# A change to a kernel

A Trainium2 kernel in raw Bass. Each change is traced through the code before it is run; then its result is given, and at the end why.

## The inputs

From the reference program:

~~~python
D_MODEL = 1024
BATCH = 1
SEQ = 256
DEPTH = 2
DEC_BATCH = 8
DEC_SEQ = 1
PAST_LEN = 256
PAGE_SIZE = 128
F32 = jnp.float32
EPS = 1e-6
POOL_WIDTH = D_MODEL // 4
POOL_GROUPS = 4
POOL_GROUP_WIDTH = POOL_WIDTH // POOL_GROUPS
POOL_WINDOWS = (2, 4, 8, 16)
POOL_PREV = max(POOL_WINDOWS) - 1
DIFF_HEADS = 4
DIFF_HEAD_DIM = D_MODEL // 16
DIFF_V_DIM = 2 * DIFF_HEAD_DIM
QK_WIDTH = DIFF_HEADS * 2 * DIFF_HEAD_DIM
ATTN_WIDTH = DIFF_HEADS * DIFF_V_DIM
Q_BLOCK = 128
SSM_WIDTH = D_MODEL // 4
SSM_GROUP_CH = 16
SSM_GROUPS = SSM_WIDTH // SSM_GROUP_CH
SSM_STATE = 64
DT_MIN = 0.001
DT_MAX = 0.1
IN_WIDTH = POOL_WIDTH + 2 * QK_WIDTH + ATTN_WIDTH + SSM_WIDTH
MIX_WIDTH = POOL_WIDTH + ATTN_WIDTH + SSM_WIDTH
NUM_BUCKETS = 32
MAX_EXACT = NUM_BUCKETS // 2
MAX_DISTANCE = 128
N_EXPERTS = 64
TOP_K = 8
N_EXPERT_GROUPS = 8
TOPK_GROUPS = 4
D_EXPERT = D_MODEL // 4
D_SHARED = D_EXPERT
ROUTED_SCALE = 2.5
kernel_name = 'hybrid_pool_diffattn_s5_moe_step'
~~~

The reference program's inputs, by name, type and shape:

~~~text
x_prompt: float32 [1, 256, 1024]
x_sample: float32 [8, 1, 1024]
cache_k: float32 [21, 2, 128, 4, 128]
cache_v: float32 [21, 2, 128, 4, 128]
state_pool: float32 [8, 2, 15, 256]
state_ssm_re: float32 [8, 2, 16, 64]
state_ssm_im: float32 [8, 2, 16, 64]
page_table: int32 [8, 2]
c_prompt: float32 [1, 1024]
c_sample: float32 [8, 1024]
rel_bias: float32 [32, 4]
w_ada: float32 [2, 1024, 6144]
b_ada: float32 [2, 6144]
norm1_g: float32 [2, 1024]
norm2_g: float32 [2, 1024]
final_g: float32 [1024]
w_in: float32 [2, 1024, 2048]
w_out: float32 [2, 1024, 1024]
pool_w: float32 [2, 4, 64, 64]
pool_scale: float32 [2, 256]
lam_q1: float32 [2, 64]
lam_k1: float32 [2, 64]
lam_q2: float32 [2, 64]
lam_k2: float32 [2, 64]
subln_g: float32 [2, 128]
ssm_a_re: float32 [2, 16, 64]
ssm_a_im: float32 [2, 16, 64]
ssm_log_dt: float32 [2, 16]
ssm_b_re: float32 [2, 16, 64, 16]
ssm_b_im: float32 [2, 16, 64, 16]
ssm_c_re: float32 [2, 16, 16, 64]
ssm_c_im: float32 [2, 16, 16, 64]
ssm_d: float32 [2, 256]
glu_w: float32 [2, 256, 256]
glu_b: float32 [2, 256]
router_w: float32 [2, 1024, 64]
router_bias: float32 [2, 64]
exp_w_gate: float32 [2, 64, 1024, 256]
exp_w_up: float32 [2, 64, 1024, 256]
exp_w_down: float32 [2, 64, 256, 1024]
shared_w_gate: float32 [2, 1024, 256]
shared_w_up: float32 [2, 1024, 256]
shared_w_down: float32 [2, 256, 1024]
~~~

## The kernel

This version passes the check below. Parts that the changes do not touch are left out, as marked.

~~~python
import math
import numpy as np
import concourse.bass as bass
from concourse import mybir
F32 = mybir.dt.float32
I32 = mybir.dt.int32
U32 = mybir.dt.uint32
ACT = mybir.ActivationFunctionType
ALU = mybir.AluOpType
AX = mybir.AxisListType
P = 128
D = 1024
KD = D // P
DEPTH = 2
NP_ = 256
NS = 8
T = NP_ + NS
NC = 1 + NS
EPS = 1e-6
POOL_W, HEADS, HD, VD = 256, 4, 64, 128
# ... lines 21 to 28 left out
PAST, PAGE = 256, 128
PAGES = PAST // PAGE
ROWS = NS * HEADS * 2
# ... lines 32 to 36 left out
ADA_SEGS, IN_SEGS, OUT_SEGS = 6 * D // 256, IN_W // 256, D // 256
WIDE_ADA, WIDE_IN = ADA_SEGS // 2, IN_SEGS // 2
ADA_FIRST = 4
ADA_IN = {ADA_FIRST: 5, ADA_FIRST + 1: 8, ADA_FIRST + 2: 11}
ADA_ATTN = ADA_FIRST + len(ADA_IN)
ADA_RING = ADA_ATTN + 1
ADA_LOAD = {ADA_FIRST: 1, ADA_FIRST + 1: 2, ADA_FIRST + 2: 3, ADA_FIRST + 3: 4}
WIDE_OUT = WIDE_IN + WIDE_ADA - ADA_RING
WIDE_SHARED = WIDE_OUT + 1
WIDE_FILLS = WIDE_SHARED + 1
NARROW_OUT = 2 * (ADA_RING - ADA_FIRST)
# ... lines 48 to 83 left out
K_LAM = K_BKT + PAST + 1
# ... lines 85 to 93 left out
def shape_constants():
# ... lines 95 to 106 left out
    row = np.arange(ROWS)
# ... lines 108 to 111 left out
    n = np.arange(PAST + 1)
    large = 16 + (np.log(np.maximum(n, 1).astype(np.float32) / 16) / math.log(8.0) * 16).astype(np.int32)
    bucket = np.where(n < 16, n, np.minimum(large, 31))
    c[bucket, K_BKT + PAST - n] = 1.0
# ... lines 116 to 134 left out
    def __init__(self, sem, per_layer, first=0):
        self.sem, self.per_layer, self.first = sem, per_layer, first
# ... lines 137 to 142 left out
        self.eng, self.sem, self.made = eng, sem, 0
# ... lines 144 to 151 left out
def program(nc, a, out):
# ... lines 153 to 170 left out
    mixT = sb("mixT", [P, KD, T])
# ... lines 172 to 177 left out
    oT = sb("oT", [P, HEADS, T])
    rowsP = sb("rowsP", [P, 4, 512])
    biasT = sb("biasT", [P, HEADS, NP_])
    biasS = sb("biasS", [ROWS, PAST + 1])
    scratch = sb("scratch", [P, 4224])
# ... lines 183 to 207 left out
    decS = sb("decS", [P, PAGES, ROWS])
    prodm = sb("prodm", [P, NS, HEADS, 2])
    qk = sb("qk", [P, NS, HEADS])
    aps = sb("aps", [ROWS, NS])
# ... lines 212 to 225 left out
    ps = keep(nc.psum_tensor("ps", [P, 8, 512], F32))
    skew = nc.dram_tensor("skew", (HEADS * P * BUCKET_COLS,), F32, kind="Internal").ap()
    hrows = nc.dram_tensor("hrows", (T, D), F32, kind="Internal").ap()
    yrows_k = nc.dram_tensor("yrows_k", (T * TOPK, D), F32, kind="Internal").ap()
    sgate = nc.dram_tensor("sgate", (NS, TOPK), F32, kind="Internal").ap()
    ident = cst[:, K_ID:K_ID + P]
    ones = cst[:, K_ONE:K_ONE + P]
    half = cst[:, K_HALF:K_HALF + 2]
    kspare = hT[:, :, :].rearrange("p k t -> p (k t)")[:, 0:2 * PAGES * 512].rearrange("p (j g n) -> p j g n", j=2, g=PAGES)
    kpages = [kbuf[:, 0], kbuf[:, 1], kspare[:, 0], kspare[:, 1]]
    vpages = [vbuf[:, 0], vbuf[:, 1], vbuf[:, 2], vbuf[:, 3], *kpages]
    xrows = projT[:, :, :].rearrange("p a b -> p (a b)")[:, 0:4 * D].rearrange("p (a b) -> p a b", a=4)
    skews = scratch[:, 0:HEADS * BUCKET_COLS].rearrange("p (h i) -> p h i", h=HEADS)
    modrow = scratch[:, 0:1024].rearrange("p (a b) -> p a b", a=2)
    modrow_late = placed("modrow_late", "cosT", 0, [P, 4, 512], F32)
    prod = scratch[:, 0:1024].rearrange("p (g n) -> p g n", g=PAGES)
    sbuf_s = scratch[:, 0:1024].rearrange("p (n m k) -> p n m k", n=2, m=2)
    sbuf_p = scratch[:, 1024:2048].rearrange("p (n m k) -> p n m k", n=2, m=2)
    sbuf_w = scratch[:, 2048:2560].rearrange("p (n k) -> p n k", n=2)
    sbuf_w0 = scratch[:, 2560:2816]
    sbuf_wT = scratch[:, 2816:3840].rearrange("p (n k q) -> p n k q", n=2, k=2)
    vflat = vbuf[:, :, :, :].rearrange("p a g n -> p (a g n)")
    ang = vflat[:, 0:4 * 512].rearrange("p (a j t) -> p a j t", a=4, j=2)
    osq = vflat[:, 0:HEADS * T].rearrange("p (h t) -> p h t", h=HEADS)
    od = vflat[:, 2 * HEADS * T:2 * HEADS * T + 512]
    oroot = vflat[:, HEADS * T:HEADS * T + T]
    rot = scratch[:, 0:3072].rearrange("p (a j t) -> p a j t", a=6, j=2)
    hs = scratch[:, 3072:3072 + 4 * T].rearrange("p (r j t) -> p r j t", r=2, j=2)
    yv = scratch[:, 3072:3072 + 2 * T].rearrange("p (a t) -> p a t", a=2)
    zv = scratch[:, 3072 + 2 * T:3072 + 4 * T].rearrange("p (a t) -> p a t", a=2)
    gv = yv
    bb = scratch[:, 3072:3328].rearrange("p (r k c) -> p r k c", r=2, k=SC)
    crow2 = scratch[:, 3328:3840].rearrange("p (r t n) -> p r t n", r=2, t=2)
    comb = scratch[0:ROWS, 1800:1800 + NS * HEADS]
    pe64 = scratch[0:ROWS, 1536:1536 + PAST + 1]
    selb = oT[0:NS, :, :].rearrange("p a b -> p (a b)")[:, 0:NS * P].rearrange("p (b q) -> p b q", b=NS)
    relbs = placed("relbs", "mixT", HEADS * P, [32, NS, HEADS, 2], F32)
    relbw = mixT[0:32, :, :].rearrange("p a b -> p (a b)")[:, 0:HEADS * P].rearrange("p (h q) -> p h q", h=HEADS)
    span = 2 * (PREV + NP_)
    ue, win_a, win_b = (vflat[:, 2048 + n * span:2048 + (n + 1) * span].rearrange("p (c t) -> p c t", c=2) for n in range(3))
    pooled = mixT[:, 0:2, :]
    act_sh = scratch[:, 0:2 * T].rearrange("p (f t) -> p f t", f=2)
    scT = scratch[0:NE, 2 * T:3 * T]
    PICK = 3 * T
    pick_b = scratch[:, PICK:PICK + 3 * TOPK * BLOCKS].rearrange("p (t k b) -> p t k b", t=3, k=TOPK)
    ROW = PICK + 3 * TOPK * BLOCKS
    pick_a = [scratch[:, ROW:ROW + TOPK * P].rearrange("p (k r) -> p k r", k=TOPK),
              oT[:, :, :].rearrange("p a b -> p (a b)")[:, 0:TOPK * P].rearrange("p (k r) -> p k r", k=TOPK)]
    order = placed("order", "bbT", 0, [P, 3, NE], F32)
    spare_upto = placed("spare_upto", "bbT", 3 * NE, [P, NE], F32)[:, :]
    spare_e = placed("spare_e", "bbT", 4 * NE, [P, SPARE], F32)[:, :]
    kept = scratch[:, ROW + TOPK * NE:ROW + TOPK * NE + 3 * NE].rearrange("p (t e) -> p t e", t=3)
    gate_of = scratch[:, ROW:ROW + TOPK * NE].rearrange("p (k e) -> p k e", k=TOPK)
    spare_is = scratch[:, PICK:PICK + SPARE * NE].rearrange("p (o e) -> p o e", o=SPARE)
    silu, act, actT = (scratch[:, PICK + 256 * n:PICK + 256 * n + 256].rearrange("p (n f) -> p n f", n=2) for n in range(3))
    raw_at = [("vbuf", 0), ("kbuf", 0), ("wide", 0), ("projT", 0), ("wide", 2 * SEG)]
    raw = [placed(f"raw{n}", of, first, [P, 2, SEG], F32) for n, (of, first) in enumerate(raw_at)]
    down_at = [("narrow", 0), ("mixT", 0), ("narrow", SEG), ("hT", 0)]
    dn = [placed(f"dn{n}", of, first, [P, 2, D], F32) for n, (of, first) in enumerate(down_at)]
    xg = [placed(f"xg{n}", "cosT", 512 * n, [P, 512], F32) for n in range(NX)]
    xTs = [placed(f"xTs{n}", "oT", 512 * n, [P, 4, P], F32) for n in range(2)]
    ytok = [placed(f"ytok{n}", "rowsP", 512 * n, [P, 512], F32) for n in range(NY)]
    htok = placed("htok", "projT", 0, [P, 3, D], F32)
    idx_x = placed("idx_x", "decS", 0, [P, BLOCKS], U32)
    idx_y = placed("idx_y", "stS", 0, [P, BLOCKS], U32)
    idx_w = placed("idx_w", "prodm", 0, [P, SPARE], U32)
    gk = placed("gk", "prodm", SPARE, [P, 3, TOPK], F32)
    gsel = placed("gsel", "qk", 0, [NS * TOPK, NS], F32)
    gflat = placed("gflat", "qk", NS, [NS * TOPK, 1], F32)
    shared_p = rowsP[:, :, :].rearrange("p a b -> p (a b)").rearrange("p (c t) -> p c t", c=KD)
    shared_s = i0t[:, 0]
    ysum = [placed("ysum0", "cosT", 0, [P, D], F32), placed("ysum1", "rowsP", D, [P, D], F32)]
    ysam = placed("ysam", "rowsP", 0, [NS * TOPK, D], F32)
    ypart_at = [("narrow", 0), ("narrow", SEG), ("vbuf", 0), ("vbuf", SEG), ("mixT", 0), ("hT", 0), ("kbuf", 0), ("sinT", 0)]
# ... lines 300 to 336 left out
    ada_loaded = [sig(f"ada_loaded{q}", 32) for q in range(ADA_FIRST)]
    x_part = sig("x_part", KD)
    ada_made = sig("ada_made", 12)
    ada_copied = sig("ada_copied", 12)
    ada_turned = sig("ada_turned", 12)
    ada_late = sig("ada_late", WIDE_ADA - ADA_FIRST)
# ... lines 343 to 357 left out
    dec_pv = sig("dec_pv", NS)
    scored = sig("scored", 2 * HEADS)
    biased_ready = sig("biased_ready", 2 * HEADS)
    negmax = sig("negmax", 2 * HEADS)
# ... lines 362 to 364 left out
    w_copied = sig("w_copied", 2 * HEADS)
    pv_made = sig("pv_made", HEADS)
    pv_copied = sig("pv_copied", HEADS)
# ... lines 368 to 382 left out
    gelu_ready, glu_gate = sig("ssm_scalar", 2).parts()
    pool_sample, st_ready, y_ready, ssm_mixed, dec_scored, dec_max, comb_ready, w32_ready, o_ready, o_var, o_root = \
# ... lines 385 to 449 left out
    def modrow_at(q):
        if q < ADA_FIRST:
            return modrow[:, q % 2, :]
        return rowsP[:, 2 + q % 2, :] if q in ADA_IN else modrow_late[:, q % 4, :]
# ... lines 454 to 507 left out
    def _(sp):
# ... lines 509 to 514 left out
        def wait_wide(layer, f):
            if f < 2:
                sp.wait_ge(ada_made.sem, ada_made.by(layer, (2, 4)[f]))
            elif f < WIDE_IN + 2:
# ... lines 519 to 521 left out
        def wide_fill(layer, f):
            ada, win = a["w_ada"][layer], a["w_in"][layer]
            wait_wide(layer, f)
            for j in range(2):
                w, s = (win, ORDER[4 * f + 2 * j] // 2) if f < WIDE_IN else (ada, 2 * (f - WIDE_IN + ADA_RING) + j)
# ... lines 527 to 530 left out
        def narrow_ada(layer, q):
            if q > ADA_FIRST:
                sp.wait_ge(ada_made.sem, ada_made.by(layer, q))
            elif layer == 0:
# ... lines 535 to 547 left out
        for q in range(ADA_FIRST):
            early_ada(0, q)
        for layer in range(DEPTH):
            wout = a["w_out"][layer]
            for f in range(WIDE_OUT):
# ... lines 553 to 556 left out
                for q in range(ADA_FIRST, ADA_RING):
# ... lines 558 to 572 left out
            def gate_up(n):
# ... lines 574 to 576 left out
                elif n == 1:
                    sp.wait_ge(ada_late.sem, ada_late.by(layer, WIDE_ADA - ADA_FIRST))
                    sp.wait_ge(ssm_mixed.sem, ssm_mixed.by(layer, 1))
                elif n == 2:
                    sp.wait_ge(out_first_used.sem, out_first_used.by(layer, 1))
                elif n == 3:
                    sp.wait_ge(hrows_stored.sem, hrows_stored.by(layer, 48))
                elif n == 4:
# ... lines 585 to 590 left out
            def down(n):
# ... lines 592 to 594 left out
                elif n == 1:
                    sp.wait_ge(out_made.sem, out_made.by(layer, KD))
                elif n == 2:
                    sp.wait_ge(sh_down.sem, sh_down.by(layer, KD))
                elif n == 3:
# ... lines 600 to 620 left out
            if layer + 1 < DEPTH:
                for q in range(ADA_FIRST):
# ... lines 623 to 641 left out
    def _(pool):
# ... lines 643 to 648 left out
        gp.memset(skews[:, :, PAST + 1:], NEG)
# ... lines 650 to 666 left out
        for layer in range(DEPTH):
# ... lines 668 to 674 left out
            pool.wait_ge(ada_made.sem, ada_made.by(layer, ADA_FIRST))
# ... lines 676 to 710 left out
            for n, name in enumerate(("k_prompt", "v_prompt")):
                o = out[name].rearrange("b l s h d -> b l s (h d)")
                for t in range(2):
                    store(o[0, layer, P * t:P * t + P, :], rowsP[:, 2 * n + t, :])
# ... lines 715 to 787 left out
    def _(pe):
        mm = nc.tensor.matmul
        def turn(dst, src, n):
            return nc.tensor.transpose(dst, src, ident[0:n, 0:n])
        def times_one(dst, src, n):
            return mm(dst, src, ident[0:n, 0:n], start=True, stop=True)
# ... lines 794 to 802 left out
        for h in range(HEADS):
            mm(ps[:, 4 + h, 0:PAST + 1], relbw[:, h, :], cst[0:32, K_BKT:K_BKT + PAST + 1],
# ... lines 805 to 810 left out
        mm(ps[0:ROWS, 2, 0:PAST + 1], relbs[:, :, :, :].rearrange("p a b c -> p (a b c)"),
           cst[0:32, K_BKT:K_BKT + PAST + 1], start=True, stop=True).then_inc(start_ready, 1)
        def warm(bank, n):
            for _ in range(n):
                mm(ps[:, bank, 0:NP_], ones, cst[:, 0:NP_], start=True, stop=True, skip_group_check=True)
        def sum_square(bank, parts, layer, k, done):
            pe.wait_ge(parts.sem, parts.by(layer, k + 1))
            ins = mm(ps[:, bank, 0:T], ones, hT[:, k, :], start=k == 0, stop=k == KD - 1, skip_group_check=True)
# ... lines 819 to 823 left out
        def ada(layer, q, bank):
            if q < ADA_FIRST:
                pe.wait_ge(ada_loaded[q].sem, ada_loaded[q].by(layer, 32))
                w = early_at(layer, q)
            elif q < ADA_RING:
                for j in range(2):
                    pe.wait_ge(*narrow_at(layer, 2 * (q - ADA_FIRST) + j))
                w = narrow
            else:
                f = q - ADA_RING + WIDE_IN
                pe.wait_ge(*wide_at(layer, f))
                w = wide[:, f % 2]
            seg = w.rearrange("p j (k n) -> p k j n", k=KD)
            for n in range(KD // 4):
                for g in range(4):
                    ins = mm(ps[32 * g:32 * g + 32, bank, :], condT[:, 2 * g + n, :], seg[:, 2 * g + n],
                             start=n == 0, stop=n == KD // 4 - 1, skip_group_check=True, tile_position=(0, 32 * g))
            ins.then_inc(ada_made.sem, 1)
        def ada_turn(layer, q, bank, first):
            pe.wait_ge(ada_copied.sem, ada_copied.by(layer, q + 1))
            rows_ = modrow_at(q)
            for j in range(4):
                ins = mm(ps[:, bank, first + NC * j:first + NC * j + NC], rows_[:, P * j:P * j + P], cst[:, K_SUM:K_SUM + NC],
                         start=True, stop=True)
            ins.then_inc(ada_turned.sem, 1)
        def ada_early(layer):
            for q in range(ADA_FIRST):
                if q >= 2:
                    pe.wait_ge(ada_copied.sem, ada_copied.by(layer, q - 1))
                ada(layer, q, q % 2)
                if q >= 1:
                    ada_turn(layer, q - 1, 2, 4 * NC * (q - 1))
                if (layer, q) == (0, 1):
                    turn_mid(0, 7)
            ada_turn(layer, ADA_FIRST - 1, 2, 4 * NC * (ADA_FIRST - 1))
# ... lines 859 to 875 left out
        for layer in range(DEPTH):
            def W(s, k=1):
                pe.wait_ge(s.sem, s.by(layer, k))
            warm(5, 7 if layer > 0 else 4)
            def drive(p):
                if p >= 1:
                    W(bu_used, p)
                for j in range(2):
# ... lines 884 to 886 left out
                    if j == 0:
                        for r in range(2):
                            ins = mm(ps[:, 6, NS * (2 * r + j):NS * (2 * r + j) + NS], bbT[rows_, r, c // 4, :], u[:, NP_:T],
                                     start=True, stop=True, skip_group_check=True, tile_position=(32 * (c % 4), 0))
                        ins.then_inc(bu_first.sem, 1)
                    for r in range(2):
                        mm(ps[:, 2 + j, NP_ * r:NP_ * r + NP_], bbT[rows_, r, c // 4, :], u[:, 0:NP_],
                           start=True, stop=True, skip_group_check=True, tile_position=(32 * (c % 4), 0))
                W(bu_first, p + 1)
                for r in range(2):
                    ins = mm(ps[:, 6, NS * (2 * r + j):NS * (2 * r + j) + NS], bbT[rows_, r, c // 4, :], u[:, NP_:T],
                             start=True, stop=True, skip_group_check=True, tile_position=(32 * (c % 4), 0))
                ins.then_inc(bu_made.sem, 1)
            def read_out(p):
                W(hs_ready, p + 1)
                for j in range(2):
                    c = 2 * p + j
                    cols = slice(32 * (c % 4), 32 * (c % 4) + 32)
                    for r in range(2):
                        ins = mm(ps[cols, 4 + c // 4, 0:T], cT[:, r, c // 4, cols], hs[:, r, j, :],
# ... lines 907 to 909 left out
            def mix_pool(c):
# ... lines 911 to 916 left out
                mm(ps[:, 7, 0:T], poolw[:, c, :], pooled[:, c, :], start=True, stop=True).then_inc(pool_made.sem, 1)
# ... lines 918 to 925 left out
            for i, c in enumerate(ORDER):
# ... lines 927 to 932 left out
                for k in range(KD):
                    if i == 0:
                        W(h_ready, 1 + k)
                    ins = mm(ps[:, i % 2, 0:T], w[:, k, P * (i % 2):P * (i % 2) + P], hT[:, k, :],
                             start=k == 0, stop=k == KD - 1)
                ins.then_inc(proj_made.sem, 1)
                for q in ADA_IN:
                    if i == ADA_IN[q]:
                        if q > ADA_FIRST:
                            W(ada_late, q - ADA_FIRST)
                        ada(layer, q, 5)
                    elif i == ADA_IN[q] + 1:
                        ada_turn(layer, q, 5, 0)
# ... lines 946 to 957 left out
                elif i == 2:
# ... lines 959 to 961 left out
                elif i == 4:
                    drive(1)
                elif i == 5:
# ... lines 965 to 967 left out
                elif i == 8:
                    drive(2)
                elif i == 9:
                    mix_pool(0)
                elif i == 10:
                    read_out(1)
                    mix_pool(1)
                elif i == 12:
                    drive(3)
                    W(pool_mixed, 2)
                    W(proj_copied, 12)
                    turn_rows(C_K, 0, 7)
                elif i == 13:
                    W(ada_late, len(ADA_IN))
                    read_out(2)
                    W(rows_out, 1)
                    turn_rows(C_K, 1, 7)
            W(proj_copied, PROJ)
            turn_samples(C_Q, HEADS, 0)
            W(rows_out, 2)
            turn_rows(C_V, 0, 7)
            turn_rows(C_V, 1, 1)
            read_out(3)
            W(rows_out, 3)
            turn_samples(C_K, HEADS, 0)
            W(bu_used, SC // 2)
            W(rows_out, 4)
            turn_samples(C_V, HEADS, 7)
            W(rows_out, 5)
            turn_samples(C_POOL, 2, 1)
            W(rows_out, 6)
            for c in range(2):
                ins = turn(ps[0:PREV, 0, P * c:P * c + P], projT[:, c, NP_ - PREV:NP_], P)
            ins.then_inc(rows_made.sem, 1)
            W(st_ready)
# ... lines 1003 to 1011 stand in the diff
                mm(ps[:, 2 + b % 2, :], selb[:, b, :], rowsS[:, 0:512], start=True, stop=True)\
                    .then_inc(q_spread.sem, 1)
                if b == 1:
                    W(gelu_ready)
                    for c in range(2):
# ... lines 1017 to 1029 stand in the diff
            mm(ps[0:ROWS, 6, PAST:PAST + 1], prodm[:, :, :, :].rearrange("p a b c -> p (a b c)"), ones[:, 0:1],
               start=True, stop=True).then_inc(dec_turned.sem, 1)
            def scores(n):
                h, i = n // 2, n % 2
                keys = P * (i + 1)
                if n >= 2:
                    W(biased_ready, n - 1)
                for m in range(2):
                    rows_ = slice(HD * m, HD * m + HD)
                    ins = mm(ps[:, 2 - 2 * i + m, 0:keys], projT[rows_, C_Q + h, P * i:P * i + P],
                             projT[rows_, C_K + h, 0:keys], start=True, stop=True, skip_group_check=True)
# ... lines 1041 to 1057 stand in the diff
                for g in range(PAGES):
                    ins = mm(ps[32 * j:32 * j + 32, 5, :], w32[:, g, b, :], vpages[b][:, g, :], start=b < 4 and g == 0,
                             stop=j > 0 and b >= 4 and g == PAGES - 1, skip_group_check=True, tile_position=(0, 32 * j))
                if b == NS - 1:
                    ins = mm(ps[0:32, 5, :], wself[:, :], rowsS[:, 1024:1536], start=False, stop=True, skip_group_check=True,
                             tile_position=(0, 0))
# ... lines 1064 to 1106 stand in the diff
                         skip_group_check=True, tile_position=(0, 32 * h))
            ins.then_inc(o_sums.sem, 1)
            out_order = [0, 1, 6, 7, 2, 3, 4, 5]
            def out_part(c, ks):
                s = c // 2
                w = (wide[:, WIDE_OUT % 2, 0] if s == 0 else narrow[:, (s - 1) % 2]).rearrange("p (k n) -> p k n", k=KD)
                for k in ks:
                    if c == 0 and k in out_order[4:]:
                        W(attn_mixed, k - 1)
                    ins = mm(ps[:, c % 4, 0:T], w[:, k, P * (c % 2):P * (c % 2) + P], mixT[:, k, :],
                             start=k == out_order[0], stop=k == out_order[-1])
                    if (c, k) == (2, out_order[4]):
                        ins.then_inc(out_first_used.sem, 1)
                return ins
            W(pool_mixed, 2)
            W(ssm_mixed)
            W(biased_ready, 2 * HEADS)
            for c in range(4):
                if c % 2 == 0:
                    pe.wait_ge(*(wide_at(layer, WIDE_OUT) if c == 0 else narrow_at(layer, NARROW_OUT)))
                out_part(c, out_order[:4])
                if c == 1:
                    W(o_root)
                    for h in range(HEADS):
                        mm(ps[:, 4 + h, 0:T], ones[32 * h:32 * h + 1, :], oroot[32 * h:32 * h + 1, :], start=True, stop=True,
                           skip_group_check=True, tile_position=(32 * h, 0)).then_inc(o_spread.sem, 1)
            for c in range(4):
                out_part(c, out_order[4:]).then_inc(out_made.sem, 1)
            for c in range(4, KD):
                if c % 2 == 0:
# ... lines 1137 to 1140 left out
            warm(7, 6)
            for k in range(KD):
                W(h_ready, KD + 1 + k)
                ins = mm(ps[0:NE, 5, 0:T], rw[:, k, :], hT[:, k, :], start=k == 0, stop=k == KD - 1)
# ... lines 1145 to 1162 left out
            for f in range(4):
                w = wide[:, 1, f // 2].rearrange("p (k n) -> p k n", k=KD)
                for k in range(KD):
                    ins = mm(ps[:, f, 0:T], w[:, k, P * (f % 2):P * (f % 2) + P], hT[:, k, :], start=k == 0, stop=k == KD - 1)
                if f in (1, 3):
                    ins.then_inc(sh_made.sem, 1)
                if f == 0:
                    W(chosen_ready)
                    before = cst[:, K_BEFORE:K_BEFORE + P]
                    for t in range(4):
                        dst = ps[:, 6, NE * t:NE * t + NE]
                        for u in range(min(t, 2) + 1):
                            ins = mm(dst, before if u == t else ones, chosen[:, u, :], start=u == 0, stop=u == t, skip_group_check=True)
                        if t == 3:
                            ins = mm(dst, ones[0:NS, :], chosen[0:NS, 2, :], start=False, stop=True, skip_group_check=True)
                    ins.then_inc(places_made.sem, 1)
            for t in range(3):
                n = P if t < 2 else NS
                W(picks_ready, t + 1)
                for k in range(TOPK):
                    ins = mm(ps[:, 6, 256:256 + BLOCKS], pick_a[t % 2][0:n, k, :], pick_b[0:n, t, k, :],
# ... lines 1184 to 1189 left out
            for c in range(KD):
                if c >= 3:
                    W(sh_copied, c - 2)
                for k in range(2):
                    ins = mm(ps[:, (4, 5, 7)[c % 3], 0:T], w[:, k, P * c:P * c + P], act_sh[:, k, :], start=k == 0, stop=k == 1)
# ... lines 1195 to 1202 left out
            def gate_up(n):
# ... lines 1204 to 1206 left out
                for k in range(KD):
                    for h in range(2):
                        ins = mm(ps[64 * h:64 * h + 64, 2 + n % 2, 0:256], xTs[n % 2][:, k % 4, 64 * (k // 4):64 * (k // 4) + 64],
                                 w[:, k, h], start=k == 0, stop=k == KD - 1, skip_group_check=True, tile_position=(0, 64 * h))
                ins.then_inc(gu_made.sem, 1)
            def down(n):
# ... lines 1213 to 1218 left out
                for j in range(2):
                    for h in range(2):
                        ins = mm(ps[64 * h:64 * h + 64, 5 + n % 2, :], actT[:, n % 2, 64 * j:64 * j + 64],
# ... lines 1222 to 1249 left out
            for c in range(KD):
                ins = mm(ps[:, c, NP_:T], ysam[:, P * c:P * c + P], gsel[:, :], start=True, stop=True, skip_group_check=True)
# ... lines 1252 to 1254 left out
            warm(7, 6)
# ... lines 1256 to 1273 left out
    def _(se):
        act_ = nc.scalar.activation
# ... lines 1276 to 1280 left out
        for h in range(HEADS):
            se.wait_ge(start_ready, KD + h + 1)
            act_(skews[:, h, 0:PAST + 1], ps[:, 4 + h, 0:PAST + 1], ACT.Copy).then_inc(start_copied_a, 1)
        quarter = sm[:, 0:1]
        def square(parts, done, layer):
            for k in range(KD):
                se.wait_ge(parts.sem, parts.by(layer, k + 1))
                act_(hT[:, k, :], xT[:, k, :], ACT.Square).then_inc(done.sem, 1)
        def ada_copy(layer, q, bank):
            se.wait_ge(ada_made.sem, ada_made.by(layer, q + 1))
            if q >= ADA_ATTN:
                se.wait_ge(ada_turned.sem, ada_turned.by(layer, q - 3))
            elif q >= 2:
                se.wait_ge(ada_turned.sem, ada_turned.by(layer, q - 1))
            act_(modrow_at(q), ps[:, bank, :], ACT.Copy).then_inc(ada_copied.sem, 1)
# ... lines 1296 to 1334 left out
        for q in range(ADA_FIRST):
            ada_copy(0, q, q % 2)
        sines(0, 0)
        for layer in range(DEPTH):
            def W(s, k=1):
                se.wait_ge(s.sem, s.by(layer, k))
            def ada_columns(q, bank, first):
                W(ada_turned, q + 1)
                act_(modT[:, 4 * q:4 * q + 4, :], ps[:, bank, first:first + 4 * NC].rearrange("p (a b) -> p a b", b=NC),
                     ACT.Copy).then_inc(ada_late.sem, 1)
# ... lines 1345 to 1348 left out
            rows_to = [(rowsP[:, 0, :], ps[:, 7, :]), (rowsP[:, 1, :], ps[:, 7, :]), (rowsS[:, 0:512], ps[0:NS, 0, :]),
                       (rowsP[:, 2, :], ps[:, 7, :]), (rowsP[:, 3, :], ps[:, 1, :]), (rowsS[:, 512:1024], ps[0:NS, 0, :]),
                       (rowsS[:, 1024:1536], ps[0:NS, 7, :]), (rowsS[:, 1536:1792], ps[0:NS, 1, 0:256]),
                       (poolrow[:, :], ps[0:PREV, 0, 0:256])]
            def copy_rows(n):
                W(rows_made, n + 1)
                act_(rows_to[n][0], rows_to[n][1], ACT.Copy).then_inc(rows_out.sem, 1)
            for i, c in enumerate(ORDER):
                W(proj_made, i + 1)
                act_(projT[:, c, :], ps[:, i % 2, 0:T], ACT.Copy).then_inc(proj_copied.sem, 1)
                for q in ADA_IN:
                    if i == ADA_IN[q]:
                        ada_copy(layer, q, 5)
                    elif i == ADA_IN[q] + 1:
                        ada_columns(q, 5, 0)
                if layer > 0 and i == 0:
                    sines(layer, 0)
                if i == 2:
                    sines(layer, 1)
                if i == 1:
                    W(b_turned)
                    act_(bbT[:, :, :, :].rearrange("p a b c -> p (a b c)"), ps[:, 7, :], ACT.Copy).then_inc(cb_copied.sem, 1)
                elif i == 7:
                    sines(layer, 2)
                    if layer == 0:
                        prepare_lam(0)
                elif i in (9, 10):
                    n = i - 9
                    W(pool_made, n + 1)
                    act_(mixT[:, n, :], ps[:, 7, 0:T], ACT.Copy, scale=pT[:, R_PS + n:R_PS + n + 1]).then_inc(pool_mixed.sem, 1)
                elif i == 12:
                    sines(layer, 3)
                    se.wait_ge(cache_stored, layer + 1)
                    copy_rows(0)
                elif i == 13:
                    copy_rows(1)
            for n in range(2, 9):
                copy_rows(n)
            W(st_turned)
            act_(strow[0:2 * SC, 0, :], ps[0:2 * SC, 6, 0:P], ACT.Copy)
            act_(strow[:, 1, :], ps[:, 6, P:2 * P], ACT.Copy).then_inc(st_copied.sem, 1)
            W(y_ready)
            act_(zv, yv, ACT.Gelu_apprx_tanh).then_inc(gelu_ready.sem, 1)
            W(glu_made)
            for c in range(2):
                ins = act_(gv[:, c, :], ps[:, 4 + c, 0:T], ACT.Sigmoid, bias=pT[:, R_GB + c:R_GB + c + 1])
# ... lines 1395 to 1407 stand in the diff
                for m in range(2):
                    ins = act_(sbuf_p[:, n % 2, m, 0:keys], sbuf_s[:, n % 2, m, 0:keys], ACT.Exp,
                               bias=sm[:, 12 + 2 * (n % 2) + m:13 + 2 * (n % 2) + m],
                               accum_out=sm[:, 16 + 2 * (n % 2) + m:17 + 2 * (n % 2) + m])
                ins.then_inc(probs.sem, 1)
            def turned(n):
                h, i = n // 2, n % 2
                W(w_turned, n + 1)
                if h >= 2:
                    W(pv_made, h - 1)
                act_(sbuf_wT[:, h % 2, 0:i + 1, P * i:P * i + P],
                     ps[:, 6, 0:P * (i + 1)].rearrange("p (t q) -> p t q", t=i + 1), ACT.Copy)\
# ... lines 1420 to 1446 stand in the diff
            act_(oroot, oroot, ACT.Sqrt).then_inc(o_sd.sem, 1)
            W(pool_prompt)
            for k in range(KD):
                W(out_added, k + 1)
                act_(hT[:, k, :], xT[:, k, :], ACT.Square).then_inc(squares_2.sem, 1)
            W(ssm_mixed)
            W(var_ready, 2)
            root()
            shift(layer, KD, 24)
            def copy_x(n):
                W(x_turned, n + 1)
                if n == 0:
                    W(table_made, 3)
                elif n >= 2:
                    W(gu_made, n - 1)
                act_(xTs[n % 2][:, :, :].rearrange("p k r -> p (k r)"), ps[:, n % 2, :], ACT.Copy).then_inc(x_copied.sem, 1)
            W(logits)
            act_(scT, ps[0:NE, 5, 0:T], ACT.Sigmoid).then_inc(scores_sig.sem, 1)
            for t in range(3):
                n = P if t < 2 else NS
                for g in range(2):
                    W(htok_made, 2 * t + g + 1)
                    act_(htok[0:n, t, :].rearrange("p (k q) -> p q k", k=KD)[:, 64 * g:64 * g + 64, :],
                         ps[0:n, (4, 7)[g], :].rearrange("p (q k) -> p q k", k=KD), ACT.Copy).then_inc(htok_copied.sem, 1)
            W(sh_made, 1)
            act_(act_sh[:, :, :], ps[:, 0:2, 0:T], ACT.Silu).then_inc(sh_silu.sem, 1)
            se.wait_ge(cache_stored, layer + 2)
            for c in range(KD):
                W(sh_down, c + 1)
                bank = (4, 5, 7)[c % 3]
                act_(shared_p[:, c, :], ps[:, bank, 0:NP_], ACT.Copy, scale=modT[:, 40 + c, 0:1])
                act_(shared_s[:, c, :], ps[:, bank, NP_:T], ACT.Copy).then_inc(sh_copied.sem, 1)
            copy_x(0)
            W(spare_ready)
            for n in range(NSTEP):
# ... lines 1482 to 1489 left out
                elif layer + 1 < DEPTH and n == PREP_STEP + 4:
                    prepare_more(layer + 1)
                    prepare_sin(layer + 1)
                elif layer + 1 < DEPTH and n == PREP_STEP + 9:
                    prepare_lam(layer + 1)
            if layer + 1 < DEPTH:
                for q in range(ADA_FIRST):
                    ada_copy(layer + 1, q, q % 2)
# ... lines 1498 to 1501 left out
        for t in range(3):
            n = P if t < 2 else NS
            se.wait_ge(last["turned"], t + 1)
            for g in range(2):
                act_(yrows[0:n, t, 512 * g:512 * g + 512], ps[0:n, 1 + 2 * t + g, :], ACT.Copy).then_inc(last["copied"], 1)
    @block.vector
    def _(dve):
# ... lines 1509 to 1525 left out
        chain(cp(biasS[:, :], ps[0:ROWS, 2, 0:PAST + 1]))
# ... lines 1527 to 1544 left out
        S = lambda n: sp_[:, n, :]
# ... lines 1546 to 1623 left out
        def modulate(layer):
            dve.wait_ge(ada_turned.sem, ada_turned.by(layer, ADA_FIRST))
# ... lines 1626 to 1655 left out
        for layer in range(DEPTH):
            def W(s, k=1):
                dve.wait_ge(s.sem, s.by(layer, k))
# ... lines 1659 to 1741 left out
            def biased_scores(n):
                h, i = n // 2, n % 2
                keys = P * (i + 1)
                W(scored, n + 1)
                if n >= 2:
                    W(probs, n - 1)
                s = sbuf_s[:, n % 2, :, 0:keys]
                stt(s, ps[:, 2 - 2 * i:4 - 2 * i, 0:keys], HD ** -0.5,
                    biasT[:, h, NP_ - keys:NP_].unsqueeze(1).to_broadcast([P, 2, keys]), ALU.mult, ALU.add)\
                    .then_inc(biased_ready.sem, 1)
                W(biased_ready, n + 1)
                mx = sm[:, 20 + 2 * (n % 2):22 + 2 * (n % 2)]
                chain(v.tensor_reduce(mx, s, AX.X, ALU.max))
                ts(sm[:, 12 + 2 * (n % 2):14 + 2 * (n % 2)], mx, -1.0, None, ALU.mult).then_inc(negmax.sem, 1)
# ... lines 1756 to 1758 left out
                if n >= 2:
                    W(w_turned, n - 1)
                p_ = sbuf_p[:, n % 2]
                rs = sm[:, 24:26]
                chain(v.reciprocal(rs, sm[:, 16 + 2 * (n % 2):18 + 2 * (n % 2)]))
                tt(sm[:, 26:27], rs[:, 1:2], neglam, ALU.mult)
                chain(ts(sbuf_w0[:, 0:keys], p_[:, 0, 0:keys], rs[:, 0:1], None, ALU.mult))
                stt(sbuf_w[:, n % 2, 0:keys], p_[:, 1, 0:keys], sm[:, 26:27], sbuf_w0[:, 0:keys], ALU.mult, ALU.add)\
                    .then_inc(w_ready.sem, 1)
            qs = projT[:, C_Q:C_Q + HEADS, NP_:T].rearrange("p h b -> p b h")
            ks = projT[:, C_K:C_K + HEADS, NP_:T].rearrange("p h b -> p b h")
            chain(tt(qk[:, :, :], qs, ks, ALU.mult))
            for m in range(2):
                ts(prodm[:, :, :, m], qk[:, :, :], half[:, m:m + 1], None, ALU.mult)
            for b in range(NS):
                W(q_spread, b + 1)
                dve.wait_ge(k_loaded[b % 4].sem, k_loaded[b % 4].by(layer, 32 * (b // 4 + 1)))
                for g in range(PAGES):
                    ins = tt(prod[:, g, :], ps[:, 2 + b % 2, :], kpages[b % 4][:, g, :], ALU.mult)
                ins.then_inc(dec_products.sem, 1)
                W(dec_products, b + 1)
                ins = v.tensor_reduce(decS[:, :, 8 * b:8 * b + 8], prod.rearrange("p g (a d) -> p g a d", d=HD), AX.X, ALU.add)
                if b == NS - 1:
                    ins.then_inc(dec_scored.sem, 1)
                else:
                    chain(ins)
                if b == 3:
                    W(glu_gate)
                    tt(mixT[:, 6:8, :], zv, gv, ALU.mult).then_inc(ssm_mixed.sem, 1)
            W(dec_turned)
# ... lines 1789 to 1801 stand in the diff
                for b in range(NS):
# ... lines 1803 to 1812 stand in the diff
                    ins.then_inc(o_ready.sem, 1)
            W(ada_late, 2 + HEADS)
            tt(modT[:, 16:40, :], modT[:, 16:40, :],
               pT[:, R_BADA + 16:R_BADA + 40].unsqueeze(2).to_broadcast([P, 24, NC]), ALU.add).then_inc(mod_ready.sem, 1)
            W(mod_ready, 2)
            scale_of_norm(1, 32, R_N2)
            W(o_sums)
            ts(oroot, ps[:, 4, 0:T], 1.0 / VD, EPS, ALU.mult, ALU.add).then_inc(o_var.sem, 1)
            W(o_sd)
            v.reciprocal(oroot, oroot).then_inc(o_root.sem, 1)
            W(o_ready)
            W(pv_copied, HEADS)
            for h in range(HEADS):
                W(o_spread, h + 1)
                stt(mixT[:, 2 + h, :], ps[:, 4 + h, 0:T], sm[:, 7:8], oT[:, h, :], ALU.mult, ALU.mult)\
                    .then_inc(attn_mixed.sem, 1)
            for c in range(KD):
                W(out_made, c + 1)
                g = modT[:, 16 + c, :]
                tt(sm[:, 32 + 8 * (c % 2):40 + 8 * (c % 2)], ps[:, c % 4, NP_:T], g[:, 1:NC], ALU.mult)
                chain(stt(xT[:, c, 0:NP_], ps[:, c % 4, 0:NP_], g[:, 0:1], xT[:, c, 0:NP_], ALU.mult, ALU.add))
                tt(xT[:, c, NP_:T], xT[:, c, NP_:T], sm[:, 32 + 8 * (c % 2):40 + 8 * (c % 2)], ALU.add).then_inc(out_added.sem, 1)
            W(out_added, KD)
            norm_root(lambda: W(sumsq, 2), 4, var_ready.sem, lambda: W(sd_ready, 2))
            norm_scale(scA[:, 1], modT[:, 24:32, :], h_scaled.sem)
            def activate(n):
                W(silu_ready, n + 1)
                tt(act[:, n % 2, :], silu[:, n % 2, :], ps[:, 2 + n % 2, 128:256], ALU.mult).then_inc(act_ready.sem, 1)
            def copy_y(n):
                W(down_made, n + 1)
# ... lines 1843 to 1848 left out
            W(ada_late, WIDE_ADA - ADA_FIRST)
# ... lines 1850 to 1954 left out
            for n in range(NSTEP):
# ... lines 1956 to 1968 left out
                elif layer + 1 < DEPTH and n == PREP_STEP + 3:
                    prepare_angle(layer + 1)
                elif layer + 1 < DEPTH and n == PREP_STEP + 5:
                    prepare_mid(layer + 1)
                elif layer + 1 < DEPTH and n == PREP_STEP + 7:
                    prepare_bc(layer + 1)
                elif layer + 1 < DEPTH and n == PREP_STEP + 8:
                    prepare_late(layer + 1)
                elif layer + 1 < DEPTH and n == PREP_STEP + 10:
# ... lines 1978 to 2034 left out
~~~

## The check

Each version is built for the chip and then run in the instruction-level simulator with its race detector on. The run must end, and the outputs must be finite and agree with the reference within bounds. A version can fail by a data race, a semaphore race, a deadlock, NaN or inf, wrong values, a read of memory that it has not written, or a refusal by the build. The simulator fills memory that was never written with NaN and refuses most reads of bytes that still belong to an earlier tile.

## Change 1, to the kernel above

~~~diff
--- before.py
+++ after.py
@@ -1003,9 +1003,8 @@
             turn(ps[0:2 * SC, 6, 0:P], stF[:, :, :].rearrange("p a b -> p (a b)"), P)
             turn(ps[:, 6, P:2 * P], stS[:, :, :, :].rearrange("p a b c -> p (a b c)"), P).then_inc(st_turned.sem, 1)
             for b in range(NS):
-                if b == 5:
+                if b == 6:
                     W(st_copied)
-                if b in (5, 7):
                     warm(6, 2)
                 if b >= 2:
                     W(dec_products, b - 1)
@@ -1017,13 +1016,17 @@
                         for k in range(2):
                             ins = mm(ps[:, 4 + c, 0:T], gluw[:, k, P * c:P * c + P], zv[:, k, :], start=k == 0, stop=k == 1)
                     ins.then_inc(glu_made.sem, 1)
-                elif b == 4:
+                elif b == 2:
                     W(rows_out, 9)
                     ada(layer, ADA_ATTN, 0)
-                elif b == 6:
+                elif b == 3:
                     ada(layer, ADA_ATTN + 1, 1)
-            W(glu_gate)
-            ada(layer, ADA_ATTN + 2, 5)
+                elif b == 4:
+                    W(glu_gate)
+                    ada_turn(layer, ADA_ATTN, 4, 256)
+                elif b == 5:
+                    ada(layer, ADA_ATTN + 2, 5)
+            ada(layer, ADA_ATTN + 3, 7)
             pe.wait_ge(dec_scored.sem, dec_scored.by(layer, 1))
             for g in range(PAGES):
                 times_one(ps[0:ROWS, 6, P * g:P * g + P], decS[:, g, :], P)
@@ -1041,17 +1044,18 @@
                 ins.then_inc(scored.sem, 1)
             W(dec_products, NS)
             scores(0)
-            ada_turn(layer, ADA_ATTN, 4, 256)
-            ada_turn(layer, ADA_ATTN + 1, 0, 0)
-            ada_turn(layer, ADA_ATTN + 2, 1, 0)
-            warm(7, 4)
+            W(ada_copied, ADA_ATTN + 2)
+            scores(1)
+            W(ada_late, len(ADA_IN) + 1)
+            ada_turn(layer, ADA_ATTN + 1, 4, 256)
+            ada_turn(layer, ADA_ATTN + 2, 5, 0)
             W(comb_ready)
+            W(ada_copied, ADA_ATTN + 4)
             for g in range(PAGES):
                 mm(ps[:, 7, 32 * g:32 * g + 32], pe64[:, P * g:P * g + P], comb[:, :], start=True, stop=True)
             mm(ps[0:NS, 7, 64:96], aps[:, :], comb[:, :], start=True, stop=True).then_inc(dec_weights.sem, 1)
+            W(w32_ready)
             W(ada_late, len(ADA_IN) + 3)
-            scores(1)
-            W(w32_ready)
             def decode_values(b):
                 j = b % 4
                 pe.wait_ge(v_loaded[j].sem, v_loaded[j].by(layer, 32 * (b // 4 + 1)))
@@ -1064,43 +1068,43 @@
                 ins.then_inc(dec_pv.sem, 1)
             for b in range(4):
                 decode_values(b)
-            ada(layer, ADA_ATTN + 3, 7)
+            ada(layer, WIDE_ADA - 1, 4)
+            ada_turn(layer, WIDE_ADA - 2, 7, 0)
+            def prompt_values(h):
+                W(w_copied, 2 * h + 2)
+                if h == 0:
+                    W(ada_copied, WIDE_ADA)
+                else:
+                    W(pv_copied, h)
+                mm(ps[:, 4, 0:NP_], rowsP[:, 2, P * h:P * h + P], sbuf_wT[:, h % 2, 0, :],
+                   start=True, stop=False)
+                mm(ps[:, 4, P:NP_], rowsP[:, 3, P * h:P * h + P], sbuf_wT[:, h % 2, 1, P:NP_],
+                   start=False, stop=True).then_inc(pv_made.sem, 1)
             for n in range(2 * HEADS):
                 h, i = n // 2, n % 2
                 if n + 2 < 2 * HEADS:
                     scores(n + 2)
-                if i == 0:
-                    if h >= 1:
-                        W(pv_copied, h)
-                    if ADA_ATTN + 3 + h < WIDE_ADA:
-                        ada_turn(layer, ADA_ATTN + 3 + h, 4, 256)
+                if i == 0 and h >= 1:
+                    prompt_values(h - 1)
+                if n == 2:
+                    W(ada_late, WIDE_ADA - ADA_FIRST - 1)
+                    ada_turn(layer, WIDE_ADA - 1, 7, 256)
                 if n >= 1:
                     W(w_copied, n)
-                    warm(6, 2)
                 W(w_ready, n + 1)
                 for t in range(i + 1):
                     ins = turn(ps[:, 6, P * t:P * t + P], sbuf_w[:, n % 2, P * t:P * t + P], P)
                 ins.then_inc(w_turned.sem, 1)
-                if i == 0:
-                    if ADA_ATTN + 4 + h < WIDE_ADA:
-                        ada(layer, ADA_ATTN + 4 + h, 7)
-                else:
-                    W(w_copied, n + 1)
-                    W(ada_late, min(len(ADA_IN) + 4 + h, WIDE_ADA - ADA_FIRST))
-                    mm(ps[:, 4, 0:NP_], rowsP[:, 2, P * h:P * h + P], sbuf_wT[:, h % 2, 0, :],
-                       start=True, stop=False)
-                    mm(ps[:, 4, P:NP_], rowsP[:, 3, P * h:P * h + P], sbuf_wT[:, h % 2, 1, P:NP_],
-                       start=False, stop=True).then_inc(pv_made.sem, 1)
                 if n == 1:
                     for b in range(4, NS):
                         decode_values(b)
-                elif n == 4:
+                elif n == 5:
                     pe.wait_ge(dec_o_copied.sem, dec_o_copied.by(layer, 1))
                     for k in range(HEADS):
                         ins = mm(ps[:, 5, 32 * k:32 * k + 32], od[:, P * k:P * k + P], cst[:, K_SUM:K_SUM + 32], start=True, stop=True)
                     ins.then_inc(dec_o_turned.sem, 1)
+            prompt_values(HEADS - 1)
             W(pv_copied, HEADS)
-            W(w_copied, 2 * HEADS)
             W(o_squared)
             for h in range(HEADS):
                 ins = mm(ps[32 * h:32 * h + 32, 4, 0:T], ones[:, 0:32], osq[:, h, :], start=True, stop=True,
@@ -1395,13 +1399,14 @@
             ins.then_inc(glu_gate.sem, 1)
             ada_copy(layer, ADA_ATTN, 0)
             ada_copy(layer, ADA_ATTN + 1, 1)
+            ada_columns(ADA_ATTN, 4, 256)
             ada_copy(layer, ADA_ATTN + 2, 5)
-            ada_columns(ADA_ATTN, 4, 256)
+            ada_copy(layer, ADA_ATTN + 3, 7)
             W(dec_max)
             act_(pe64[:, :], pe64[:, :], ACT.Exp, bias=sm[0:ROWS, 9:10], accum_out=sm[0:ROWS, 10:11])\
                 .then_inc(dec_exp.sem, 1)
-            ada_columns(ADA_ATTN + 1, 0, 0)
-            ada_columns(ADA_ATTN + 2, 1, 0)
+            ada_columns(ADA_ATTN + 1, 4, 256)
+            ada_columns(ADA_ATTN + 2, 5, 0)
             def exps(n):
                 keys = P * (n % 2 + 1)
                 W(negmax, n + 1)
@@ -1420,27 +1425,32 @@
                     .then_inc(w_copied.sem, 1)
             exps(0)
             exps(1)
-            ada_copy(layer, ADA_ATTN + 3, 7)
+            ada_copy(layer, WIDE_ADA - 1, 4)
+            ada_columns(WIDE_ADA - 2, 7, 0)
+            def copy_values(h):
+                W(pv_made, h + 1)
+                act_(oT[:, h, 0:NP_], ps[:, 4, 0:NP_], ACT.Copy).then_inc(pv_copied.sem, 1)
+            def square_values(h):
+                W(pv_copied, h + 1)
+                if h == 0:
+                    W(dec_pv, 4)
+                act_(osq[:, h, 0:NP_], oT[:, h, 0:NP_], ACT.Square)
             for n in range(2 * HEADS):
                 h = n // 2
-                if n >= 1 and n + 1 < 2 * HEADS:
-                    exps(n + 1)
-                if n % 2 == 0 and ADA_ATTN + 3 + h < WIDE_ADA:
-                    ada_columns(ADA_ATTN + 3 + h, 4, 256)
+                if n % 2 == 0 and h >= 1:
+                    copy_values(h - 1)
+                if n == 2:
+                    ada_columns(WIDE_ADA - 1, 7, 256)
                 turned(n)
-                if n % 2 == 0:
-                    if ADA_ATTN + 4 + h < WIDE_ADA:
-                        ada_copy(layer, ADA_ATTN + 4 + h, 7)
-                else:
-                    W(pv_made, h + 1)
-                    act_(oT[:, h, 0:NP_], ps[:, 4, 0:NP_], ACT.Copy).then_inc(pv_copied.sem, 1)
-                    W(pv_copied, h + 1)
-                    if n == 1:
-                        W(dec_pv, 4)
-                    act_(osq[:, h, 0:NP_], oT[:, h, 0:NP_], ACT.Square)
-                if n == 2:
+                if n + 2 < 2 * HEADS:
+                    exps(n + 2)
+                if n % 2 == 0 and h >= 1:
+                    square_values(h - 1)
+                if n == 3:
                     W(dec_pv, NS)
                     act_(od, ps[:, 5, :], ACT.Copy).then_inc(dec_o_copied.sem, 1)
+            copy_values(HEADS - 1)
+            square_values(HEADS - 1)
             W(o_ready)
             act_(osq[:, :, NP_:T], oT[:, :, NP_:T], ACT.Square).then_inc(o_squared.sem, 1)
             W(o_var)
@@ -1789,13 +1799,14 @@
             chain(stt(pe64[:, :], ps[0:ROWS, 6, 0:PAST + 1], HD ** -0.5, biasS[:, :], ALU.mult, ALU.add))
             chain(v.reduce_max(sm[0:ROWS, 8:9], pe64[:, :], AX.X))
             ts(sm[0:ROWS, 9:10], sm[0:ROWS, 8:9], -1.0, None, ALU.mult).then_inc(dec_max.sem, 1)
+            biased_scores(0)
             W(dec_exp)
             v.reciprocal(sm[0:ROWS, 11:12], sm[0:ROWS, 10:11])
             chain(stt(sm[0:ROWS, 8:9], cst[0:ROWS, K_M1:K_M1 + 1], sm[0:ROWS, 6:7], cst[0:ROWS, K_M0:K_M0 + 1], ALU.mult, ALU.add))
             ts(aps[:, :], cst[0:ROWS, K_AB:K_AB + NS], pe64[:, PAST:PAST + 1], None, ALU.mult)
             ts(comb[:, :], cst[0:ROWS, K_CMB:K_CMB + 32], sm[0:ROWS, 8:9], sm[0:ROWS, 11:12], ALU.mult, ALU.mult)\
                 .then_inc(comb_ready.sem, 1)
-            biased_scores(0)
+            biased_scores(1)
             W(dec_weights)
             cp(wself[:, :], ps[0:NS, 7, 64:96])
             for g in range(PAGES):
@@ -1803,10 +1814,10 @@
                     ins = cp(w32[:, g, b, 4 * b:4 * b + 4], ps[:, 7, 32 * g + 4 * b:32 * g + 4 * b + 4])
             ins.then_inc(w32_ready.sem, 1)
             for n in range(2 * HEADS):
-                if n + 1 < 2 * HEADS:
-                    biased_scores(n + 1)
                 weights(n)
-                if n == 5:
+                if n + 2 < 2 * HEADS:
+                    biased_scores(n + 2)
+                if n == 6:
                     W(dec_o_turned)
                     for h in range(HEADS):
                         ins = cp(oT[:, h, NP_:T], ps[:, 5, 32 * h:32 * h + 32].rearrange("p (b h) -> p h b", h=HEADS)[:, h, :])
~~~

### Trace

1. The hunks in order.
 - PE, sample loop: `W(st_copied)` and one bank 6 `warm` move to b=6. `ada` q=7 moves to b=2 (bank 0) and q=8 to b=3 (bank 1). `ada_turn` q=7 goes to b=4 (bank 4, columns 256..291), `ada` q=9 to b=5 (bank 5), and `ada` q=10 comes after the loop (bank 7).
 - PE, after `scores(0)`: `scores(1)` comes before `W(comb_ready)`. The turns of q=8 and q=9 go to banks 4 and 5. `W(ada_copied, 11)` is added.
 - PE, prompt loop: `ada` q=11 uses bank 4, and the turns of q=10 and q=11 use bank 7. `prompt_values` is delayed to the next even trip, and the `dec_o_turned` work moves to n=5.
 - ACT: the copies and columns are reordered to match. `exps` runs two ahead, and `copy_values` and `square_values` are delayed.
 - DVE: `biased_scores(0)` moves before `W(dec_exp)`, and `biased_scores(1)` before `W(dec_weights)`. The loop runs `weights(n)` and then `biased_scores(n+2)`; the oT copy moves to n=6.

2. Constants. ADA_SEGS=24, so WIDE_ADA=12. WIDE_IN=4, ADA_FIRST=4, ADA_ATTN=7, ADA_RING=8. Thus q runs 7..11, and q=8..11 read wide fills 4..7, in slots 0,1,0,1. The waits for fills 6 and 7 and their place in the SP queue are left out, so nothing is concluded about them.

3. Are banks 0, 1, 5 and 7 free for the early `ada`? `W(rows_out, 9)` at b=2 covers all nine row copies out of banks 0, 1 and 7. Bank 5 was last read by the sigmoid, and `W(glu_gate)` at b=4 precedes `ada` q=9 at b=5. Bank 4 at b=4 is covered by the same wait.

4. Can b=4 hang? `ada_turn` q=7 needs `ada_copied` 8. ACT reaches that copy after its row copies, `st_turned`, gelu and the sigmoid. The sigmoid needs `glu_made`, issued at b=1, and the copy needs `ada_made` 8 from b=2. DVE's `W(glu_gate)` at b=3 needs only the sigmoid. The chain moves.

5. Is bank 6 clean for `warm`? The state turns sit there and ACT reads them. `W(st_copied)` at b=6 stands directly before the only remaining warm, so it is ordered.

6. After the loop, `scores(0)` writes banks 2 and 3 after `W(dec_products, NS)`. `scores(1)` has i=1 and writes banks 0 and 1. `W(ada_copied, 9)` means q=7 and q=8 are copied out, so both banks are free. The turn of q=8 into bank 4 follows `W(ada_late, 4)`, which covers the read of q=7's columns. The turn of q=9 into bank 5 waits inside `ada_turn` for `ada_copied` 10. `W(ada_copied, 11)` guards bank 7 before the weight products.

7. Does DVE's new order deadlock? `biased_scores(0)` waits `scored` 1, issued before PE waits `comb_ready`. `dec_exp` needs ACT past `ada_copy` q=10, whose matmul is already issued. `biased_scores(1)` waits `scored` 2, and PE issued `scores(1)` before `W(comb_ready)`. DVE reaches `W(dec_weights)`, and PE can supply it. No cycle.

8. Moving `biased_scores(1)` ahead of `W(dec_weights)` lets `negmax` reach 2 sooner. What does `exps(1)` write then? `sbuf_p = scratch[:, 1024:2048]` is split n=2, m=2, k=256. Entry n=0 is columns 1024..1535 and entry n=1 is 1536..2047. `exps(1)` has keys=256 and writes m=0 at 1536..1791 and m=1 at 1792..2047, on all 128 partitions.

9. Who else uses those columns? `pe64 = scratch[0:ROWS, 1536:1793]` and `comb = scratch[0:ROWS, 1800:1832]`, ROWS=64. PE reads both in `mm(ps[:, 7, ...], pe64[:, P * g:P * g + P], comb[:, :])` and reads comb again in the aps product that increments `dec_weights`. `exps(1)` overwrites every byte of both.

10. Is there an order between those matmuls and `exps(1)`? ACT's waits after the decode exponential are `ada_turned` 9 and 10 for the two columns, `negmax` 1, then `negmax` 2.
 - The turns of q=8 and q=9 are issued before `W(comb_ready)` on PE, so they say nothing of the later matmuls.
 - `negmax` 2 comes from DVE after `comb_ready`, `scored` 2 and `biased_ready` 2. `scored` 2 is incremented by `scores(1)`, now before the weight matmuls.
 - `exps` holds no wait but `W(negmax, n + 1)`; the lines from there to its `probs` increment are all printed.
 - `dec_weights` is awaited only by DVE, after `biased_scores(1)`.

11. The old order shows what is lost. `biased_scores(1)` stood in the loop after `W(dec_weights)` and the w32 copies, and PE's `scores(1)` stood after the weight matmuls. `negmax` 2 then implied that pe64 and comb had been read. Both links go away here. The Trainium skill's architecture overview states that engines run in parallel and synchronize only through semaphores, so queue positions on PE and ACT give no order. The write is therefore unordered with the reads.

12. Does DVE itself race with `exps(1)` on pe64? Its reads of pe64 and write of comb come before `biased_scores(1)` and carry completion through `comb_ready` at least. `comb_ready` is incremented by the last of them, on an in-order engine, and `negmax` 2 follows. `exps(0)` stays in 1024..1535 and touches neither view. Only `exps(1)` against PE remains.

13. The prompt loop.
 - n=0: `scores(2)` needs `biased_ready` 1. DVE's `weights(0)` needs `probs` 1, and `biased_scores(2)` then has `scored` 3 and `probs` 1.
 - n=2: `prompt_values(0)` waits `w_copied` 2 and `ada_copied` 12, and ACT has copied q=11 from bank 4 before its loop. The turn of q=11 into bank 7 waits `ada_late` 7, the columns of q=10. ACT then takes `pv_made` 1.
 - n=5: PE waits `dec_o_copied`. ACT does that at n=3 after `exps(5)`, which needs `scored` 6, issued by PE at n=3.
 - n=6: DVE's `W(dec_o_turned)` follows `weights(6)`, and PE supplied it at n=5.
 - End: `prompt_values(3)`, `copy_values(3)`, then `W(pv_copied, HEADS)`. No cycle in the printed lines.

14. The reuse of sbuf_p holds, since `exps(2)` needs `negmax` 3, which DVE issues after `weights(0)`. osq covers vflat 0..1055, pages 0 and 1, guarded by `W(dec_pv, 4)`. od lies in page 2, and its copy waits `dec_pv` 8.

15. Weighing. The one fault found is the unguarded overwrite of pe64 and comb by `exps(1)` while PE may still read them for the decode weights. The missing order exists on every schedule, in layer 0 already. Wrong decode values would be a consequence only if the timing goes badly, whereas the race detector should report the missing edge itself. The forecast is a data race in SBUF scratch columns 1536..1831 between ACT and PE.

Verdict before the run: it fails with a data race (chance of passing: 4 in 100).

### Result

The version failed with a data race.

~~~text
RaceCondition: Single-core race (core 0)
WRITE(scratch) without proper synchronization with prior op READ(scratch) which is PE instruction #424, but this WRITE is only synchronized with PE instructions through #423.
Prior Instruction I-4260 :  PE Matmult wait:S[ada_copied]>=11 out=[dt.float32@ps_set+3584:[[4096, 128], [1, 32]]] in=[dt.float32@scratch_set+1800:[[4224, 64], [1, 32]], dt.float32@scratch_set+1536:[[4224, 64], [1, 128]]] start_tensor_calc=True stop_tensor_calc=True tile_size=(64, 128) tile_position=(0, 0) 
Current Instruction I-12163 : ACT Activation wait:S[negmax]>=2 out=[dt.float32@scratch_set+1536:[[4224, 128], [1, 256]], dt.float32@sm_set+18:[[64, 128], [1, 1]]] in=[dt.float32@scratch_set+512:[[4224, 128], [1, 256]], dt.float32@sm_set+14:[[64, 128], [1, 1]], 1, 0] func=ActivationFunctionType.Exp 
~~~

## Trying a fix

Steps 8 to 11 found this fault. I-12163 is `exps(1)`, writing `scratch` from 1536 after `negmax` 2; I-4260, PE #424, is the first decode-weight product, reading `pe64` at 1536 and `comb` at 1800. ACT needs `dec_weights`, incremented by the last product, before `exps(1)`, which leaves both early `biased_scores` in place.

~~~diff
--- before.py
+++ after.py
@@ -1425,4 +1425,5 @@
                     .then_inc(w_copied.sem, 1)
             exps(0)
+            W(dec_weights)
             exps(1)
             ada_copy(layer, WIDE_ADA - 1, 4)
~~~

The last of the three products increments `dec_weights`, so ACT's wait covers every PE read of `pe64` and `comb`. PE reaches it with `comb_ready`, `ada_copied` 11 and `ada_late` 4, all supplied before ACT waits, so no cycle forms. The extra waiter changes no count. The printed prompt loop keeps its bank and buffer orders. What remains is a fault that the first one hid, above all the left-out fill waits for q=11. Chance of passing: 88 in 100.

The patched version passed the check.

The pass confirms that ACT's wait on `dec_weights` supplies the missing order and that the simulator finds no further fault, also none in the left-out fill waits for q=11; the patched version was not run on a chip. One reason in the try was loose: `comb_ready` comes from DVE and may arrive while ACT already waits. No cycle forms because DVE needs only ACT's `dec_exp` for it, and nothing that ACT does after the new wait. The patch cures the fault. It gives up the overlap of `exps(1)` with the weight products and keeps both early `biased_scores`. Moving `pe64` and `comb` out of `sbuf_p`, to storage that is free at that time, would mend it in another place.

## Why change 1 failed

The case is decided by the code's addresses and waits: a write into storage shared by two views needs an order after every engine's reads of the old contents. In the earlier order DVE's `W(dec_weights)` gave it, because `biased_scores(1)` came later. The Trainium skill's architecture overview says that engines run in parallel and synchronize only through semaphores, so on a chip PE could multiply prompt probabilities in place of the decode ones.

The trace in hindsight. The forecast was right, by the real cause. Steps 8 to 11 decided it, and they hold. Step 2 left the SP waits for the wide fills open because those lines are left out. The failing run does not settle that, nor all of the deadlock reasoning of steps 4, 7 and 13. The patched version passed with the same order of instructions and one more wait on ACT, which supports those steps in the simulator.

To carry over. When a change hoists a producer's work ahead of a wait, list each buffer aliased to what the downstream engine writes, and check that its waits before the write, taken together, still imply that all readers of the old contents are done.
